# A change to a kernel

A Trainium2 kernel in raw Bass. Each change is traced through the code before it is run; then its result is given, and at the end why.

## The inputs

From the reference program:

~~~python
D_MODEL = 1024
BATCH = 1
SEQ = 128
DEPTH = 4
DEC_BATCH = 1
DEC_SEQ = 128
PAST_LEN = 128
GRID_W = 64
N_MIXERS = 4
N_LAYERS_FOURIER = (DEPTH + 3) // 4
N_LAYERS_NA = (DEPTH + 2) // 4
N_LAYERS_GMLP = (DEPTH + 1) // 4
N_LAYERS_SSD = DEPTH // 4
N_MOD = 6
EPS = 1e-6
NEG_INF = -1e30
FNET_GROUPS = 8
FNET_GROUP_DIM = D_MODEL // FNET_GROUPS
NA_HEADS = 16
NA_HEAD_DIM = D_MODEL // NA_HEADS
NA_WIN_ROWS_MAX = 8
NA_WIN_COLS = 16
NA_COL_BLOCK = 16
NA_COL_BAND = NA_COL_BLOCK + NA_WIN_COLS
CTX_Q_BLOCK = 128
GMLP_CHUNK = 128
GMLP_DFF = 2 * D_MODEL
GMLP_GROUPS = 8
GMLP_GROUP_DIM = GMLP_DFF // GMLP_GROUPS
SSD_D_INNER = 2 * D_MODEL
SSD_HEAD_DIM = 64
SSD_HEADS = SSD_D_INNER // SSD_HEAD_DIM
SSD_GROUPS = 8
SSD_STATE = 128
SSD_CONV = 4
SSD_CHUNK = 128
SSD_CONV_DIM = SSD_D_INNER + 2 * SSD_GROUPS * SSD_STATE
SSD_PROJ = SSD_D_INNER + SSD_CONV_DIM + 2 * SSD_HEADS
MOE_GROUPS = 4
MOE_EXPERTS_PER_GROUP = 4
MOE_EXPERTS = MOE_GROUPS * MOE_EXPERTS_PER_GROUP
~~~

The reference program's inputs, by name, type and shape:

~~~text
x_prompt: float32 [1, 128, 1024]
x_sample: float32 [1, 128, 1024]
cache_k: float32 [1, 1, 16, 128, 64]
cache_v: float32 [1, 1, 16, 128, 64]
state_ssm_fwd: float32 [1, 1, 32, 64, 128]
state_ssm_bwd: float32 [1, 1, 32, 64, 128]
c: float32 [1, 1024]
c_ctx: float32 [1024]
ada_w: float32 [4, 1024, 6144]
ada_b: float32 [4, 6144]
norm1_g: float32 [4, 1024]
norm2_g: float32 [4, 1024]
final_g: float32 [1024]
fnet_w_o: float32 [1, 1024, 1024]
na_w_qkv: float32 [1, 1024, 3072]
na_w_o: float32 [1, 1024, 1024]
na_rpb: float32 [1, 16, 15, 31]
gmlp_w_in: float32 [1, 1024, 4096]
gmlp_g_v: float32 [1, 2048]
gmlp_w_s: float32 [1, 8, 128, 128]
gmlp_b_s: float32 [1, 8, 128]
gmlp_w_out: float32 [1, 2048, 1024]
ssd_w_in: float32 [1, 1024, 6208]
ssd_conv_w: float32 [1, 4, 4096]
ssd_conv_b: float32 [1, 4096]
ssd_a_log: float32 [1, 2, 32]
ssd_dt_bias: float32 [1, 2, 32]
ssd_d_skip: float32 [1, 32]
ssd_g_norm: float32 [1, 2048]
ssd_w_out: float32 [1, 2048, 1024]
moe_w_gr: float32 [4, 1024, 4]
moe_b_gr: float32 [4, 4]
moe_w_er: float32 [4, 1024, 16]
moe_b_er: float32 [4, 16]
moe_w_gate: float32 [4, 16, 1024, 512]
moe_w_up: float32 [4, 16, 1024, 512]
moe_w_down: float32 [4, 16, 512, 1024]
~~~

## The kernel

This version passes the check below. Parts that the changes do not touch are left out, as marked.

~~~python
import numpy as np
import concourse.bass as bass
from concourse import mybir
from contextlib import ExitStack
FP32 = mybir.dt.float32
ALU = mybir.AluOpType
ACT = mybir.ActivationFunctionType
AX = mybir.AxisListType
P = 128
D = 1024
DC = D // P
S = 2
T = S * P
DEPTH = 4
EPS = 1e-6
RING = 4
SLOT_COLS = 512
NMOD = 6
HEADS = 16
HD = 64
E = 16
EG = 4
FF = 512
# ... lines 24 to 27 left out
SH = 32
# ... lines 29 to 38 stand in the diff
for _name, _w in VECS:
# ... lines 40 to 46 stand in the diff
    with ctx:
        def sb(name, shape):
            return ctx.enter_context(nc.sbuf_tensor(name, shape, FP32))
        def sem(name):
            return ctx.enter_context(nc.semaphore(name))
        ring = sb("ring", [P, RING, DC * SLOT_COLS])
        hid = sb("hid", [P, S, D])
        xn = sb("xn", [P, S, D])
        at = sb("at", [P, DC, T])
        gate = sb("gate", [P, 2, S, D])
        acc = sb("acc", [P, S, D])
        mats = sb("mats", [P, len(MATS), P])
        vecs = sb("vecs", [P, VEC_COLS])
        cond = sb("condT", [P, DC, S])
        modt = sb("modt", [P, NMOD * DC, S])
# ... lines 62 to 64 left out
        first = sb("first", [P, EG])
        finalg = sb("finalg", [P, D])
        stat = sb("stat", [P, 32])
        outtmp = sb("outtmp", [P, 2, SLOT_COLS])
# ... lines 69 to 75 stand in the diff
            assert at0 + n <= ARENA, (at0, n)
            v = arena[:, at0:at0 + n]
            if len(shape) == 2:
                v = v.rearrange("p (a b) -> p a b", a=shape[0])
# ... lines 80 to 87 stand in the diff
        kT = carve(2048, DC, T)
        vtok = carve(4096, S, D)
# ... lines 90 to 120 left out
        psum = ctx.enter_context(nc.psum_tensor("psum", [P, 8, 512], FP32))
        ps = [psum[:, i, :] for i in range(8)]
        def bank(i, *shape):
            v = ps[i][:, :int(np.prod(shape))]
            if len(shape) == 2:
                v = v.rearrange("p (a b) -> p a b", a=shape[0])
            elif len(shape) == 3:
                v = v.rearrange("p (a b c) -> p a b c", a=shape[0], b=shape[1])
            return v
        def vec(name):
            n, w = VEC_AT[name]
            return vecs[:, n:n + w]
        def mat(name):
            return mats[:, MAT_AT[name], :]
        def slot(k):
            return ring[:, k % RING, :].rearrange("p (c n) -> p c n", c=DC)
        def slot_down(k):
            return ring[:, k % RING, :].rearrange("p (c n) -> p c n", c=FF // P)
        full = [sem(f"ring_full{i}") for i in range(RING)]
        slot_done = sem("slot_done")
# ... lines 141 to 143 left out
        ada_ev = sem("ada_ev")
        gsc_ready = sem("gsc_ready")
        gate_mm, gate_ev = sem("gate_mm"), sem("gate_ev")
        sq_done, var_ready, rstd_ready, xn_ready = sem("sq_done"), sem("var_ready"), sem("rstd_ready"), sem("xn_ready")
        tr_mm, at_act, at_dve = sem("tr_mm"), sem("at_act"), sem("at_dve")
        o_mm, h_ready = sem("o_mm"), sem("h_ready")
# ... lines 150 to 157 stand in the diff
        kt_mm, kt_ev = sem("ktok_mm"), sem("ktok_ev")
        s_mm, nm_ready, e_ready, p_ready = sem("scores_mm"), sem("nmax_ready"), sem("exp_ready"), sem("prob_ready")
        t_mm, pt_ready, av_mm, ot_ready = sem("probT_mm"), sem("probT_ready"), sem("av_mm"), sem("oT_ready")
        m_mm, m_ev = sem("gmlp_mm"), sem("gmlp_ev")
        vsq, vvar, vrstd, vn_ready = sem("v_sq"), sem("v_var"), sem("v_rstd"), sem("vn_ready")
        sp_mm, sp_ev = sem("spatial_mm"), sem("gated_ready")
# ... lines 164 to 166 left out
        adt_ready, cum_mm, edec_ready = sem("adt_ready"), sem("cum_mm"), sem("edec_ready")
        z_mm, z_ev = sem("z_mm"), sem("z_ev")
        xt_mm, xt_ev, tt_ready = sem("xtok_mm"), sem("xtok_ev"), sem("tri_dt_ready")
        seg_mm, seg_ready, dec_ready, m_ready = sem("seg_mm"), sem("seg_ready"), sem("decay_ready"), sem("mix_ready")
        dtx_ready, yg_mm, y_done = sem("dtx_ready"), sem("yg_mm"), sem("y_done")
        off_ev, h0_in, st_out = sem("off_ev"), sem("h0_in"), sem("st_out")
# ... lines 173 to 184 stand in the diff
        block = ctx.enter_context(nc.Block())
        @block.sync
        def _(sp):
            def load(k, dst, src, i=None, per=0):
                if i is not None:
                    sp.wait_ge(slot_done, i * per + (k - RING + 1))
                elif k >= RING:
# ... lines 192 to 206 stand in the diff
                elif l == 1:
# ... lines 208 to 215 left out
                for q, it in enumerate(todo):
                    if it is None:
                        load(k + q, slot(k + q)[:, :, 0:64], block_of(a["ssd_w_in"][0], 0, slice(2 * D + XBC, 2 * D + XBC + 64)))
                    else:
                        w, r0, j = it
# ... lines 221 to 233 stand in the diff
            pool.dma_start(mats[:, :, :], a["mats"]).then_inc(consts_in, 16)
            pool.dma_start(hid[:, 0, :], a["x_prompt"][0]).then_inc(consts_in, 16)
            pool.dma_start(hid[:, 1, :], a["x_sample"][0]).then_inc(consts_in, 16)
            pool.dma_start(wr[:, :, :, 0:EG], a["wgr"]).then_inc(consts_in, 16)
            pool.dma_start(wr[:, :, :, EG:NR], a["wer"]).then_inc(consts_in, 16)
# ... lines 239 to 243 left out
            for n, l in enumerate(LAYERS):
# ... lines 245 to 262 left out
                if l == 3:
# ... lines 264 to 268 left out
                    for u in range(S * SG):
# ... lines 270 to 283 left out
                        else:
                            pool.wait_ge(off_ev, u + 1)
                            for d, name in enumerate(("new_state_ssm_fwd", "new_state_ssm_bwd")):
# ... lines 287 to 292 stand in the diff
            pool.wait_ge(fin_out, 16 * S)
            if 1 in LAYERS:
# ... lines 295 to 298 left out
        def _(pe):
            def arrive(k, i=None, per=0):
                if i is None:
                    pe.wait_ge(full[k % RING], 16 * (k // RING + 1))
                else:
                    pe.wait_ge(full[k % RING], i * (16 * per // RING) + 16 * (k // RING + 1))
            def dense_chan(k, m, dst, src=at, nk=DC):
                for c in range(nk):
                    last = nc.tensor.matmul(dst, slot(k)[:, c, m * P:(m + 1) * P], src[:, c, :],
                                            start=(c == 0), stop=(c == nk - 1))
                return last
# ... lines 310 to 314 left out
            def out_proj(n, k, src, halves):
                for j in range(2):
                    for kk in range(halves):
                        arrive(k)
                        for s in range(S):
                            last = dense_tok(k, s, ps[4 + 2 * j + s][:, :], src, kk * DC, DC, kk == 0, kk == halves - 1)
                            if kk == halves - 1 and s == 0:
# ... lines 322 to 327 stand in the diff
                    pe.wait_ge(xn_ready, S * t + s + 1)
                    for h in range(2):
                        for c in range(4):
                            last = nc.tensor.transpose(bank(2 * s + h, 4, P)[:, c, :],
                                                       xn[:, s, (4 * h + c) * P:(4 * h + c + 1) * P], mat("ident"))
                        last.then_inc(tr_mm, 1)
# ... lines 334 to 355 stand in the diff
# ... lines 356 to 383 left out
                            nc.tensor.matmul(dst, src[:, gi, 0, :], mat("seq_c"), start=True, stop=False)
                            last = nc.tensor.matmul(dst, src[:, gi, 1, :], mat("seq_ns"), start=False, stop=True)
# ... lines 386 to 414 left out
                            last = nc.tensor.transpose(bank(4 + h, 4, P)[:, c, :], kT[:, 4 * h + c, 0:P], mat("ident"))
# ... lines 416 to 532 left out
                        nc.tensor.transpose(ps[0][:, 0:P], xbcT[:, 2 * g, tok], mat("ident"))
                        nc.tensor.transpose(ps[0][:, P:2 * P], xbcT[:, 2 * g + 1, tok], mat("ident"))
                        nc.tensor.transpose(ps[0][:, 2 * P:3 * P], xbcT[:, 16 + g, tok], mat("ident"))
# ... lines 536 to 541 left out
                            nc.tensor.matmul(ps[1 + d][:, :], mat("ones"), ttri[:, d, :], start=True, stop=False)
# ... lines 543 to 580 left out
                for s in range(S):
                    for c in range(DC):
# ... lines 583 to 612 stand in the diff
            act.wait_ge(consts_in, 16 * 9)
            A(cond[:, :, :], vec("cond").rearrange("p (c s) -> p c s", s=S), ACT.Silu).then_inc(cond_ready, 1)
# ... lines 615 to 632 left out
            for n, l in enumerate(LAYERS):
# ... lines 634 to 751 left out
                norm(n, 1)
# ... lines 753 to 769 stand in the diff
            V = nc.vector
            count = [0]
            def link(ins):
# ... lines 773 to 781 stand in the diff
                link(V.tensor_scalar(stat[:, col_out:col_out + 1], stat[:, col_in:col_in + 1], 1.0 / width, EPS, ALU.mult, ALU.add))
                V.reciprocal(stat[:, col_out:col_out + 1], stat[:, col_out:col_out + 1]).then_inc(signal, 1)
# ... lines 784 to 805 left out
            def add_mixer(n, k_last):
                for j in range(2):
                    for s in range(S):
                        if s:
                            dve.wait_ge(slot_done, k_last[j] + 1)
                        else:
                            dve.wait_ge(o_mm, 2 * n + j + 1)
# ... lines 813 to 823 stand in the diff
                dve.wait_ge(route_mm, n + 1)
                link(V.tensor_tensor(rlog[:, :, :], bank(4, S, NR), rbias[:, l, :].unsqueeze(1).to_broadcast([P, S, NR]), ALU.add))
# ... lines 826 to 835 stand in the diff
                link(V.tensor_reduce(one(2), R(5), AX.X, ALU.max))
                V.tensor_tensor(R(6), R(5), one(2).to_broadcast([P, S, EG]), ALU.subtract).then_inc(rexp_in, 1)
# ... lines 838 to 845 left out
                link(V.tensor_reduce(one(5), R(12), AX.X, ALU.add))
# ... lines 847 to 866 stand in the diff
                                                  g.unsqueeze(2).to_broadcast([P, DC, S]), ALU.add, ALU.mult)
# ... lines 868 to 879 left out
                    link(V.tensor_tensor(rpb, rpb, mat("na_mask").unsqueeze(1).to_broadcast([P, HEADS, P]), ALU.add))
# ... lines 881 to 933 left out
                else:
# ... lines 935 to 973 left out
                    for u in range(S * SG):
# ... lines 975 to 1000 left out
                        if s == 1:
                            for d in range(2):
                                cols = slice(d * 256, (d + 1) * 256)
# ... lines 1004 to 1011 left out
                    for s in range(S):
                        dve.wait_ge(yrstd, s + 1)
# ... lines 1014 to 1049 stand in the diff
             "gmlp_w_in", "gmlp_b_s", "gmlp_w_out", "ssd_w_in", "ssd_a_log", "ssd_dt_bias", "ssd_d_skip", "ssd_w_out",
# ... lines 1051 to 1054 left out
def constant_matrices():
    i = np.arange(P)
    r, c = i[:, None], i[None, :]
    angle = 2 * np.pi * ((r * c) % P) / P
# ... lines 1059 to 1065 stand in the diff
def columns(x):
    return np.asarray(x).reshape(-1, P).T
def lay_out(x):
    x = {k: np.asarray(v) for k, v in x.items()}
    arrays = {k: np.ascontiguousarray(x[k]) for k in _AS_GIVEN}
    cond = np.stack([x["c_ctx"].reshape(DC, P), x["c"][0].reshape(DC, P)], 1)
# ... lines 1072 to 1098 left out
~~~

## The check

Each version is built for the chip and then run in the instruction-level simulator with its race detector on. The run must end, and the outputs must be finite and agree with the reference within bounds. A version can fail by a data race, a semaphore race, a deadlock, NaN or inf, wrong values, a read of memory that it has not written, or a refusal by the build. The simulator fills memory that was never written with NaN and refuses most reads of bytes that still belong to an earlier tile.

## Change 1, to the kernel above

~~~diff
--- before.py
+++ after.py
@@ -29,10 +29,12 @@
 XBC = 4096
 ARENA = 15616
 LAYERS = (0, 1, 2, 3)
-XU = 4
+XG = E // EG
 ADA_LOADS = NMOD * D // SLOT_COLS
 MIX_LOADS = {0: 2, 1: 8, 2: 12, 3: 17}
 MOE_LOADS = 3 * E
+PLAIN = ["G0", "U0", "G1", "U1", "D0", "G2", "U2", "D1", "G3", "U3", "D2", "D3"]
+MIXED = ["G0", "U0", "G1", "U1", "D0", "A0", "G2", "U2", "D1", "A1", "G3", "U3", "D2", "A2", "D3", "A3"]
 VECS = [("g1", DEPTH * DC), ("g2", DEPTH * DC), ("ada_b", DEPTH * NMOD * DC), ("cond", DC * S),
         ("gv", GDFF // P), ("gn", 2 * D // P), ("conv_w", 4 * XBC // P), ("conv_b", XBC // P)]
 VEC_AT, _n = {}, 0
@@ -40,7 +42,7 @@
     VEC_AT[_name] = (_n, _w)
     _n += _w
 VEC_COLS = _n
-MATS = ["ident", "ones", "t_le", "t_ge", "t_gt", "t_lt", "dft_c", "dft_s", "seq_c", "seq_ns", "na_mask"]
+MATS = ["ident", "ones", "t_le", "t_ge", "t_gt", "t_lt", "dft_c", "dft_s", "seq_c", "seq_ns", "na_mask", "iota"]
 MAT_AT = {m: i for i, m in enumerate(MATS)}
 def build(nc, a, o):
     ctx = ExitStack()
@@ -69,7 +71,9 @@
         rt = sb("rt", [P, 24, S, EG])
         rlog = sb("rlog", [P, S, NR])
         rsel = sb("rsel", [P, S, EG, EG])
-        comb = sb("comb", [P, S, E])
+        posr = sb("posr", [P, S + 1, EG])
+        ovi = ctx.enter_context(nc.sbuf_tensor("ovi", [P, 2], mybir.dt.int32))
+        ovs = sb("ovs", [P, 8, EG])
         arena = sb("arena", [P, ARENA])
         def carve(at0, *shape):
             n = int(np.prod(shape))
@@ -80,8 +84,15 @@
             elif len(shape) == 3:
                 v = v.rearrange("p (a b c) -> p a b c", a=shape[0], b=shape[1])
             return v
-        actT = carve(0, 4, T)
-        sgl = carve(1024, 4, T)
+        xg = carve(0, DC, P)
+        onehot = carve(1024, S, P)
+        ghT = carve(1280, EG + 1, T)
+        ysb = carve(2560, EG + 1, D)
+        sgl = carve(7680, 1, FF)
+        actv = carve(8192, 1, FF)
+        actT = carve(8704, FF // P, P)
+        wsl = carve(9216, EG + 1, XG)
+        wov = carve(9280, DC, SLOT_COLS)
         f1 = carve(0, 2, 512)
         ft = carve(1024, DC, T)
         qT = carve(0, DC, T)
@@ -150,8 +161,16 @@
         route_mm = sem("route_mm")
         rexp = sem("router_exp_ready")
         rexp_in = sem("router_exp_in")
-        g_mm, sg_ready, act_ready = sem("g_mm"), sem("sg_ready"), sem("act_ready")
-        y_mm, y_ev = sem("y_mm"), sem("y_ev")
+        tok_mm, tok_ev = sem("tok_mm"), sem("tok_ev")
+        pos_mm, oh_ready, ov_known = sem("pos_mm"), sem("group_onehot_ready"), sem("ov_known")
+        onehot_ready, gt_mm, gt_ev = sem("onehot_ready"), sem("gt_mm"), sem("gt_ev")
+        xg_mm, xg_act, xg_dve = sem("xg_mm"), sem("xg_act"), sem("xg_dve")
+        sg_ready, act_ready, actT_mm, actT_ev = sem("sg_ready"), sem("act_ready"), sem("actT_mm"), sem("actT_ev")
+        y_ev, out_mm = sem("y_ev"), sem("out_mm")
+        v_oh, v_gt, v_gt_ev, v_xg, v_xg_ev = sem("v_oh"), sem("v_gt"), sem("v_gt_ev"), sem("v_xg"), sem("v_xg_ev")
+        v_w, v_done, v_sg, v_act, v_t, v_t_ev = sem("v_w"), sem("v_done"), sem("v_sg"), sem("v_act"), sem("v_t"), sem("v_t_ev")
+        v_chain = sem("v_chain")
+        v_y_ev, v_out, v_added = sem("v_y_ev"), sem("v_out"), sem("v_added")
         dve_chain, pool_chain = sem("dve_chain"), sem("pool_chain")
         f1_mm, f1_ev, f2_mm, ft_ready = sem("f1_mm"), sem("f1_ev"), sem("f2_mm"), sem("ft_ready")
         qk_mm, qk_ev, v_mm, v_ev = sem("qk_mm"), sem("qk_ev"), sem("v_mm"), sem("v_ev")
@@ -173,12 +192,14 @@
         ysq, yvar, yrstd, yn_ready, yt_mm, yt_ev = (sem("y_sq"), sem("y_var"), sem("y_rstd"), sem("yn_ready"),
                                                      sem("yT_mm"), sem("yT_ready"))
         kv_out, fin_ready, fin_out = sem("kv_out"), sem("fin_ready"), sem("fin_out")
-        def ada_base(n):
-            return sum(ADA_LOADS + MIX_LOADS[x] + MOE_LOADS for x in LAYERS[:n])
+        def moe_loads(n):
+            return MOE_LOADS + (ADA_LOADS if n + 1 < len(LAYERS) else 0)
         def mix_base(n):
-            return ada_base(n) + ADA_LOADS
+            return ADA_LOADS + sum(MIX_LOADS[x] + moe_loads(i) for i, x in enumerate(LAYERS[:n]))
         def moe_base(n):
             return mix_base(n) + MIX_LOADS[LAYERS[n]]
+        def order(n, last):
+            return PLAIN if last or n + 1 == len(LAYERS) else MIXED
         def block_of(w, rows0, cols):
             return w[rows0:rows0 + D, cols].rearrange("(c p) n -> p c n", p=P)
         ctx.enter_context(nc.allow_non_contiguous_dma("small constants, weight blocks by rows"))
@@ -192,15 +213,9 @@
                     sp.wait_ge(slot_done, k - RING + 1)
                 sp.dma_start(dst, src).then_inc(full[k % RING], 16)
             for n, l in enumerate(LAYERS):
-                k = ada_base(n)
                 if n == 0:
                     for j in range(ADA_LOADS):
-                        load(k + j, slot(k + j), block_of(a["ada_w"][l], 0, slice(j * SLOT_COLS, (j + 1) * SLOT_COLS)))
-                else:
-                    with sp.Fori(0, ADA_LOADS // RING) as i:
-                        for j in range(RING):
-                            load(k + j, slot(k + j), block_of(
-                                a["ada_w"][l], 0, bass.ds(i * (RING * SLOT_COLS) + j * SLOT_COLS, SLOT_COLS)), i, RING)
+                        load(j, slot(j), block_of(a["ada_w"][l], 0, slice(j * SLOT_COLS, (j + 1) * SLOT_COLS)))
                 k = mix_base(n)
                 if l == 0:
                     todo = [(a["fnet_w_o"][0], 0, j) for j in range(2)]
@@ -221,13 +236,25 @@
                         load(k + q, slot(k + q), block_of(w, r0, slice(j * SLOT_COLS, (j + 1) * SLOT_COLS)))
                 assert len(todo) == MIX_LOADS[l]
                 k = moe_base(n)
-                with sp.Fori(0, E // XU) as i:
-                    for x in range(XU):
-                        for q, w in enumerate(("moe_w_gate", "moe_w_up", "moe_w_down")):
-                            kk = k + 3 * x + q
-                            rows = a[w][l].rearrange("e (c p) n -> e p c n", p=P)
-                            src = rows[bass.ds(i * XU + x, 1)].rearrange("o p c n -> p (o c) n")
-                            load(kk, slot_down(kk) if q == 2 else slot(kk), src, i, 3 * XU)
+                def group_loads(k, i, last):
+                    seq = order(n, last)
+                    for q, (what, x) in enumerate(seq):
+                        x = int(x)
+                        if what == "A":
+                            cols = bass.ds(i * (XG * SLOT_COLS) + x * SLOT_COLS, SLOT_COLS)
+                            src, dst = block_of(a["ada_w"][LAYERS[n + 1]], 0, cols), slot(k + q)
+                        else:
+                            w = a[{"G": "moe_w_gate", "U": "moe_w_up", "D": "moe_w_down"}[what]][l]
+                            rows = w.rearrange("e (c p) n -> e p c n", p=P)
+                            src = rows[bass.ds(i * XG + x, 1)].rearrange("o p c n -> p (o c) n")
+                            dst = slot_down(k + q) if what == "D" else slot(k + q)
+                        if last:
+                            load(k + q, dst, src)
+                        else:
+                            load(k + q, dst, src, i, len(seq))
+                with sp.Fori(0, EG - 1) as i:
+                    group_loads(k, i, False)
+                group_loads(k + (EG - 1) * len(order(n, False)), EG - 1, True)
         @block.gpsimd
         def _(pool):
             pool.dma_start(vecs[:, :], a["vecs"]).then_inc(consts_in, 16)
@@ -287,6 +314,20 @@
                                 pool.dma_start(
                                     o[name][0, 0, g * HPG:(g + 1) * HPG].rearrange("(a b) p n -> (b p) a n", a=2),
                                     stout[:, 0, d * 256:(d + 1) * 256].rearrange("p (a n) -> p a n", a=2)).then_inc(st_out, 16)
+                pool.wait_ge(ov_known, n + 1)
+                flag = pool.value_load(ovi[0:1, 0:1], min_val=0, max_val=1)
+                base = pool.value_load(ovi[0:1, 1:2], min_val=0, max_val=E - XG)
+                with pool.If(flag > 0):
+                    pool.wait_ge(v_oh, n + 1)
+                    for x in range(XG):
+                        for q, w in enumerate(("moe_w_gate", "moe_w_up", "moe_w_down")):
+                            if n or x or q:
+                                pool.wait_ge(v_done, 3 * (XG * n + x) + q)
+                            rows = a[w][l].rearrange("e (c p) n -> e p c n", p=P)[bass.ds(base + x, 1)]
+                            dst = wov if q < 2 else wov.rearrange("p c n -> p (c n)").rearrange("p (c n) -> p c n", c=FF // P)
+                            pool.dma_start(dst, rows.rearrange("o p c n -> p (o c) n")).then_inc(v_w, 16)
+                with pool.Else():
+                    pool.sem_inc(v_w, 16 * 3 * XG)
             for s in range(S):
                 pool.wait_ge(fin_ready, s + 1)
                 pool.dma_start(o["y_prompt" if s == 0 else "y_sample"][0], xn[:, s, :]).then_inc(fin_out, 16)
@@ -322,6 +363,12 @@
                                 last.then_inc(o_mm, 1)
                         last.then_inc(slot_done, 1)
                         k += 1
+            def ada_block(k, dst):
+                for m in range(4):
+                    for c in range(DC):
+                        last = nc.tensor.matmul(dst[:, m * S:(m + 1) * S], slot(k)[:, c, m * P:(m + 1) * P], cond[:, c, :],
+                                                start=(c == 0), stop=(c == DC - 1))
+                last.then_inc(slot_done, 1)
             def norm_transposes(n, which):
                 t = 2 * n + which
                 for s in range(S):
@@ -334,22 +381,11 @@
             pe.wait_ge(consts_in, 16 * 9)
             pe.wait_ge(cond_ready, 1)
             for n, l in enumerate(LAYERS):
-                k0 = ada_base(n)
-                def ada_slot(j, i=None):
-                    arrive(k0 + j, i, RING)
-                    dst = bank(j % 2, 4, S)
-                    for m in range(4):
-                        for c in range(DC):
-                            last = nc.tensor.matmul(dst[:, m, :], slot(k0 + j)[:, c, m * P:(m + 1) * P], cond[:, c, :],
-                                                    start=(c == 0), stop=(c == DC - 1))
-                    last.then_inc(slot_done, 1)
-                if n:
-                    pe.wait_ge(h_ready, 8 * n)
-                with pe.Fori(0, ADA_LOADS // RING) as i:
-                    for j in range(RING):
-                        pe.wait_ge(ada_ev, i * RING + (ADA_LOADS * n + j + 1))
-                        ada_slot(j, i)
-                pe.wait_ge(ada_ev, ADA_LOADS * (n + 1) + 2)
+                if n == 0:
+                    for j in range(ADA_LOADS):
+                        arrive(j)
+                        ada_block(j, bank(3, ADA_LOADS, 4 * S)[:, j, :])
+                pe.wait_ge(ada_ev, n + 1)
                 for q in range(8):
                     w, s, h = q // 4, (q // 2) % 2, q % 2
                     if q >= 2:
@@ -583,30 +619,148 @@
                         last = nc.tensor.matmul(bank(4, S, NR)[:, s, :], at[:, c, s * P:(s + 1) * P], wr[:, l, c, :],
                                                 start=(c == 0), stop=(c == DC - 1))
                 last.then_inc(route_mm, 1)
+                for s in range(S):
+                    for h in range(2):
+                        for c in range(4):
+                            last = nc.tensor.transpose(bank(2 * s + h, 4, P)[:, c, :], at[:, 4 * h + c, s * P:(s + 1) * P], mat("ident"))
+                        last.then_inc(tok_mm, 1)
+                pe.wait_ge(oh_ready, n + 1)
+                oh = [rt[:, 4, s, :] for s in range(S)]
+                nc.tensor.matmul(ps[5][:, 0:EG], mat("t_lt"), oh[0], start=True, stop=True)
+                nc.tensor.matmul(ps[5][:, EG:2 * EG], mat("t_lt"), oh[1], start=True, stop=False)
+                nc.tensor.matmul(ps[5][:, EG:2 * EG], mat("ones"), oh[0], start=False, stop=True)
+                nc.tensor.matmul(ps[5][:, 2 * EG:3 * EG], mat("ones"), oh[0], start=True, stop=False)
+                nc.tensor.matmul(ps[5][:, 2 * EG:3 * EG], mat("ones"), oh[1], start=False, stop=True).then_inc(pos_mm, 1)
+                def gather_rows(rows_done, places_done):
+                    for s in range(S):
+                        nc.tensor.transpose(ps[2][:, s * P:(s + 1) * P], onehot[:, s, :], mat("ident"))
+                    for s in range(S):
+                        last = nc.tensor.matmul(ps[2][:, T:T + XG], onehot[:, s, :], rt[:, 12, s, :], start=(s == 0), stop=(s == 1))
+                    last.then_inc(places_done, 1)
+                    for c in range(DC):
+                        for s in range(S):
+                            last = nc.tensor.matmul(bank(4 + c // 4, 4, P)[:, c % 4, :], xn[:, s, c * P:(c + 1) * P], onehot[:, s, :],
+                                                    start=(s == 0), stop=(s == 1))
+                        if c % 4 == 3:
+                            last.then_inc(rows_done, 1)
+                def gather(i):
+                    pe.wait_ge(onehot_ready, i + (EG * n + 1))
+                    pe.wait_ge(gt_ev, i + EG * n)
+                    if not (isinstance(i, int) and i == 0):
+                        pe.wait_ge(actT_ev, i * XG + (E * n - 1))
+                    gather_rows(xg_mm, gt_mm)
+                def rows_times(dst, blk, cols=slice(0, SLOT_COLS)):
+                    for c in range(DC):
+                        last = nc.tensor.matmul(dst, xg[:, c, :], blk[:, c, cols], start=(c == 0), stop=(c == DC - 1))
+                    return last
+                def act_transposes():
+                    for c in range(FF // P):
+                        last = nc.tensor.transpose(bank(2, 4, P)[:, c, :], actv[:, 0, c * P:(c + 1) * P], mat("ident"))
+                    return last
+                def down(blk, start, stop):
+                    for j in range(2):
+                        for c in range(FF // P):
+                            last = nc.tensor.matmul(ps[6 + j][:, :], actT[:, c, :], blk[:, c, j * SLOT_COLS:(j + 1) * SLOT_COLS],
+                                                    start=(start and c == 0), stop=(stop and c == FF // P - 1))
+                    return last
+                def group(k, i, last_group):
+                    seq = order(n, last_group)
+                    per = len(seq)
+                    ks = {w: k + q for q, w in enumerate(seq)}
+                    def at_hand(w):
+                        if last_group:
+                            arrive(ks[w])
+                        else:
+                            arrive(ks[w], i, per)
+                    def turned(x):
+                        return i * XG + (E * n + x)
+                    def gate_product(x):
+                        at_hand(f"G{x}")
+                        pe.wait_ge(sg_ready, turned(x))
+                        rows_times(ps[0][:, :], slot(ks[f"G{x}"])).then_inc(slot_done, 1)
+                    def up_product(x):
+                        at_hand(f"U{x}")
+                        pe.wait_ge(act_ready, turned(x))
+                        rows_times(ps[1][:, :], slot(ks[f"U{x}"])).then_inc(slot_done, 1)
+                    def transposes(x):
+                        pe.wait_ge(act_ready, turned(x + 1))
+                        if x == XG - 1:
+                            if not last_group:
+                                pe.wait_ge(gt_ev, i + (EG * n + 2))
+                            else:
+                                pe.wait_ge(actT_ev, turned(x))
+                        else:
+                            pe.wait_ge(actT_ev, turned(x))
+                            if x == 0:
+                                pe.wait_ge(gt_ev, i + (EG * n + 1))
+                        act_transposes().then_inc(actT_mm, 1)
+                    def down_product(x):
+                        at_hand(f"D{x}")
+                        pe.wait_ge(actT_ev, turned(x + 1))
+                        if x == 0:
+                            pe.wait_ge(y_ev, i + EG * n)
+                        down(slot_down(ks[f"D{x}"]), x == 0, x == XG - 1).then_inc(slot_done, 1)
+                    def ada_product(x):
+                        if f"A{x}" in ks:
+                            at_hand(f"A{x}")
+                            ada_block(ks[f"A{x}"], ps[3][:, bass.ds(i * (16 * S) + x * 4 * S, 4 * S)])
+                    pe.wait_ge(xg_act, i + (EG * n + 1))
+                    pe.wait_ge(xg_dve, i + (EG * n + 1))
+                    gate_product(0)
+                    up_product(0)
+                    for x in range(1, XG):
+                        gate_product(x)
+                        transposes(x - 1)
+                        up_product(x)
+                        down_product(x - 1)
+                        ada_product(x - 1)
+                    if not last_group:
+                        gather(i + 1)
+                    transposes(XG - 1)
+                    down_product(XG - 1)
+                    ada_product(XG - 1)
+                pe.wait_ge(tok_ev, 4 * (n + 1))
+                gather(0)
+                flag = pe.value_load(ovi[0:1, 0:1], min_val=0, max_val=1)
                 k = moe_base(n)
-                with pe.Fori(0, E // XU) as i:
-                    for x in range(XU):
-                        x0 = E * n + x
-                        for w in range(2):
-                            kk = k + 3 * x + w
-                            arrive(kk, i, 3 * XU)
-                            for h in range(2):
-                                pe.wait_ge(act_ready, i * (2 * XU) + (2 * x0 + h + 1))
-                                for m in range(2):
-                                    last = dense_chan(kk, 2 * h + m, bank(2 * w + h, 2, T)[:, m, :])
-                                last.then_inc(slot_done if h else g_mm, 1)
-                        kk = k + 3 * x + 2
-                        arrive(kk, i, 3 * XU)
-                        pe.wait_ge(act_ready, i * (2 * XU) + (2 * x0 + 4))
-                        for s in range(S):
-                            for j in range(2):
-                                b = 2 * s + j
-                                pe.wait_ge(y_ev, i * (4 * XU) + (4 * x0 + b + 1))
-                                for c in range(FF // P):
-                                    last = nc.tensor.matmul(ps[4 + b][:, :], actT[:, c, s * P:(s + 1) * P],
-                                                            slot_down(kk)[:, c, j * SLOT_COLS:(j + 1) * SLOT_COLS],
-                                                            start=(c == 0), stop=(c == FF // P - 1))
-                                last.then_inc(slot_done if b == 3 else y_mm, 1)
+                with pe.Fori(0, EG - 1) as i:
+                    group(k, i, False)
+                group(k + (EG - 1) * len(order(n, False)), EG - 1, True)
+                pe.wait_ge(y_ev, EG * (n + 1))
+                def scatter(groups, out_sem):
+                    for s in range(S):
+                        for j in range(2):
+                            for q, g in enumerate(groups):
+                                last = nc.tensor.matmul(ps[4 + 2 * s + j][:, :], ghT[:, g, s * P:(s + 1) * P],
+                                                        ysb[:, g, j * SLOT_COLS:(j + 1) * SLOT_COLS],
+                                                        start=(q == 0), stop=(q == len(groups) - 1))
+                            last.then_inc(out_sem, 1)
+                with pe.If(flag > 0):
+                    pe.wait_ge(v_oh, n + 1)
+                    gather_rows(v_xg, v_gt)
+                    pe.wait_ge(v_xg_ev, 2 * (n + 1))
+                    with pe.Fori(0, XG) as x:
+                        for q in range(2):
+                            pe.wait_ge(v_w, x * 48 + (16 * 12 * n + 16 * (q + 1)))
+                            rows_times(ps[q][:, :], wov).then_inc(v_done, 1)
+                        pe.wait_ge(v_act, x + (XG * n + 1))
+                        pe.wait_ge(v_gt_ev, n + 1)
+                        act_transposes().then_inc(v_t, 1)
+                        pe.wait_ge(v_t_ev, x + (XG * n + 1))
+                        pe.wait_ge(v_w, x * 48 + (16 * 12 * n + 48))
+                        if True:
+                            pe.wait_ge(v_y_ev, x + XG * n)
+                            down(wov.rearrange("p c n -> p (c n)").rearrange("p (c n) -> p c n", c=FF // P), True, True).then_inc(v_done, 1)
+                    pe.wait_ge(v_y_ev, XG * (n + 1))
+                    scatter([EG], v_out)
+                    pe.wait_ge(v_added, 4 * (n + 1))
+                with pe.Else():
+                    pe.sem_inc(v_gt, 1)
+                    pe.sem_inc(v_xg, 2)
+                    pe.sem_inc(v_done, 3 * XG)
+                    pe.sem_inc(v_t, XG)
+                    pe.sem_inc(v_out, 4)
+                scatter(range(EG), out_mm)
         @block.scalar
         def _(act):
             A = nc.scalar.activation
@@ -753,17 +907,64 @@
                 for r in range(2):
                     act.wait_ge(rexp_in, 2 * n + r + 1)
                     A(rt[:, 2 + 5 * r, :, :], rt[:, 1 + 5 * r, :, :], ACT.Exp).then_inc(rexp, 1)
+                def group(k, i, last_group):
+                    seq = order(n, last_group)
+                    ks = {w: k + q for q, w in enumerate(seq)}
+                    def product(w):
+                        if last_group:
+                            act.wait_ge(slot_done, ks[w] + 1)
+                        else:
+                            act.wait_ge(slot_done, i * len(seq) + (ks[w] + 1))
+                    def silu(x):
+                        product(f"G{x}")
+                        act.wait_ge(act_ready, i * XG + (E * n + x))
+                        A(sgl[:, 0, :], ps[0][:, :], ACT.Silu).then_inc(sg_ready, 1)
+                    def transposed(x):
+                        act.wait_ge(actT_mm, i * XG + (E * n + x + 1))
+                        A(actT[:, :, :], bank(2, 4, P), ACT.Copy).then_inc(actT_ev, 1)
+                    silu(0)
+                    for x in range(1, XG):
+                        silu(x)
+                        transposed(x - 1)
+                    if not last_group:
+                        gathered(i + 1)
+                    transposed(XG - 1)
+                    product("D3")
+                    A(ysb[:, bass.ds(i, 1), :].rearrange("p o (j n) -> p (o j) n", j=2), psum[:, 6:8, :], ACT.Copy).then_inc(y_ev, 1)
+                def gathered(i):
+                    act.wait_ge(gt_mm, i + (EG * n + 1))
+                    A(ghT[:, bass.ds(i, 1), :], ps[2][:, 0:T].unsqueeze(1), ACT.Copy)
+                    A(wsl[:, bass.ds(i, 1), :], ps[2][:, T:T + XG].unsqueeze(1), ACT.Copy).then_inc(gt_ev, 1)
+                    act.wait_ge(xg_mm, i * 2 + (2 * EG * n + 1))
+                    A(xg[:, 0:4, :], bank(4, 4, P), ACT.Copy).then_inc(xg_act, 1)
+                for s in range(S):
+                    for h in range(2):
+                        act.wait_ge(tok_mm, 4 * n + 2 * s + h + 1)
+                        A(xn[:, s, h * 512:(h + 1) * 512], ps[2 * s + h][:, :], ACT.Copy).then_inc(tok_ev, 1)
+                gathered(0)
+                flag = act.value_load(ovi[0:1, 0:1], min_val=0, max_val=1)
                 k = moe_base(n)
-                with act.Fori(0, E // XU) as i:
-                    for x in range(XU):
-                        x0 = E * n + x
-                        for h in range(2):
-                            if h:
-                                act.wait_ge(slot_done, i * (3 * XU) + (k + 3 * x + 1))
-                            else:
-                                act.wait_ge(g_mm, i * (2 * XU) + (2 * x0 + 1))
-                            act.wait_ge(act_ready, i * (2 * XU) + (2 * x0 + h + 1))
-                            A(sgl[:, 2 * h:2 * h + 2, :], bank(h, 2, T), ACT.Silu).then_inc(sg_ready, 1)
+                with act.Fori(0, EG - 1) as i:
+                    group(k, i, False)
+                group(k + (EG - 1) * len(order(n, False)), EG - 1, True)
+                with act.If(flag > 0):
+                    act.wait_ge(v_gt, n + 1)
+                    A(ghT[:, EG, :], ps[2][:, 0:T], ACT.Copy)
+                    A(wsl[:, EG, :], ps[2][:, T:T + XG], ACT.Copy).then_inc(v_gt_ev, 1)
+                    for h in range(2):
+                        act.wait_ge(v_xg, 2 * n + h + 1)
+                        A(xg[:, 4 * h:4 * h + 4, :], bank(4 + h, 4, P), ACT.Copy).then_inc(v_xg_ev, 1)
+                    with act.Fori(0, XG) as x:
+                        act.wait_ge(v_done, x * 3 + (3 * XG * n + 1))
+                        act.wait_ge(v_act, x + XG * n)
+                        A(sgl[:, 0, :], ps[0][:, :], ACT.Silu).then_inc(v_sg, 1)
+                        act.wait_ge(v_t, x + (XG * n + 1))
+                        A(actT[:, :, :], bank(2, 4, P), ACT.Copy).then_inc(v_t_ev, 1)
+                with act.Else():
+                    act.sem_inc(v_gt_ev, 1)
+                    act.sem_inc(v_xg_ev, 2)
+                    act.sem_inc(v_sg, XG)
+                    act.sem_inc(v_t_ev, XG)
             norm(len(LAYERS), 0)
         @block.vector
         def _(dve):
@@ -773,9 +974,6 @@
                 count[0] += 1
                 ins.then_inc(dve_chain, 1)
                 dve.wait_ge(dve_chain, count[0])
-            V.memset(stat[:, 24:25], 0.0).then_inc(ada_ev, 2)
-            V.memset(stat[:, 25:26], 0.0).then_inc(act_ready, 2)
-            V.memset(stat[:, 26:27], 0.0).then_inc(y_ev, 4)
             dve.wait_ge(consts_in, 16 * 9)
             dve.wait_ge(pool_chain, EG)
             def root_input(col_in, col_out, width, signal):
@@ -813,11 +1011,15 @@
                         cols = slice(j * 512, (j + 1) * 512)
                         link(V.tensor_tensor(outtmp[:, s, :], ps[4 + 2 * j + s][:, :], gate[:, 0, s, cols], ALU.mult))
                         V.tensor_tensor(hid[:, s, cols], hid[:, s, cols], outtmp[:, s, :], ALU.add).then_inc(h_ready, 1)
-            def first_of_max(vals, m, tmp, onehot):
+            def first_of_max(vals, m, tmp, onehot, signal=None):
                 link(V.tensor_tensor(tmp, vals, m.to_broadcast([P, S, EG]), ALU.is_equal))
                 link(V.tensor_tensor(tmp, tmp, first[:, :].unsqueeze(1).to_broadcast([P, S, EG]), ALU.mult))
                 link(V.tensor_reduce(m, tmp, AX.X, ALU.max))
-                link(V.tensor_tensor(onehot, tmp, m.to_broadcast([P, S, EG]), ALU.is_equal))
+                last = V.tensor_tensor(onehot, tmp, m.to_broadcast([P, S, EG]), ALU.is_equal)
+                if signal is None:
+                    link(last)
+                else:
+                    last.then_inc(signal, 1)
             def route(n, l):
                 R = lambda q: rt[:, q, :, :]
                 one = lambda q: rt[:, 16 + q, :, 0:1]
@@ -826,10 +1028,11 @@
                 gl = rlog[:, :, 0:EG]
                 link(V.tensor_reduce(one(0), gl, AX.X, ALU.max))
                 V.tensor_tensor(R(1), gl, one(0).to_broadcast([P, S, EG]), ALU.subtract).then_inc(rexp_in, 1)
-                first_of_max(gl, one(0), R(3), R(4))
+                first_of_max(gl, one(0), R(3), R(4), oh_ready)
                 dve.wait_ge(rexp, 2 * n + 1)
                 link(V.tensor_reduce(one(1), R(2), AX.X, ALU.add))
                 link(V.reciprocal(one(1), one(1)))
+                dve.wait_ge(oh_ready, n + 1)
                 link(V.tensor_tensor(rsel[:, :, :, :], rlog[:, :, EG:NR].rearrange("p s (g e) -> p s g e", g=EG),
                                      R(4).unsqueeze(3).to_broadcast([P, S, EG, EG]), ALU.mult))
                 link(V.tensor_reduce(R(5), rsel[:, :, :, :].rearrange("p s g e -> p s e g"), AX.X, ALU.add))
@@ -847,20 +1050,29 @@
                 link(V.reciprocal(one(5), one(5)))
                 link(V.tensor_tensor(one(5), one(5), one(1), ALU.mult))
                 link(V.tensor_tensor(R(12), R(12), one(5).to_broadcast([P, S, EG]), ALU.mult))
-                link(V.tensor_tensor(comb[:, :, :].rearrange("p s (g e) -> p s g e", g=EG),
-                                     R(4).unsqueeze(3).to_broadcast([P, S, EG, EG]),
-                                     R(12).unsqueeze(2).to_broadcast([P, S, EG, EG]), ALU.mult))
+                dve.wait_ge(pos_mm, n + 1)
+                link(V.tensor_copy(posr[:, :, :], bank(5, S + 1, EG)))
+                O = lambda q: ovs[:, q, :]
+                link(V.tensor_scalar(O(0), posr[:, S, :], float(P), None, ALU.is_gt))
+                link(V.tensor_tensor(O(1), O(0), first[:, :], ALU.mult))
+                link(V.tensor_reduce(O(2)[:, 0:1], O(0), AX.X, ALU.max))
+                link(V.tensor_reduce(O(2)[:, 1:2], O(1), AX.X, ALU.add))
+                link(V.tensor_scalar(O(2)[:, 2:3], O(2)[:, 0:1], float(EG), None, ALU.mult))
+                link(V.tensor_tensor(O(2)[:, 2:3], O(2)[:, 2:3], O(2)[:, 1:2], ALU.subtract))
+                link(V.tensor_scalar(O(2)[:, 1:2], O(2)[:, 2:3], float(XG), None, ALU.mult))
+                V.tensor_copy(ovi[:, :], O(2)[:, 0:2]).then_inc(ov_known, 1)
+            def build_onehot(n, i):
+                for s in range(S):
+                    last = V.tensor_scalar(onehot[:, s, :], mat("iota"), posr[:, s, bass.ds(i, 1)], rt[:, 4, s, bass.ds(i, 1)],
+                                           ALU.is_equal, ALU.mult)
+                last.then_inc(onehot_ready, 1)
             for n, l in enumerate(LAYERS):
-                k0 = ada_base(n)
-                ab = vec("ada_b")
-                with dve.Fori(0, ADA_LOADS // RING) as i:
-                    for j in range(RING):
-                        dve.wait_ge(slot_done, i * RING + (k0 + j + 1))
-                        V.tensor_tensor(
-                            modt[:, bass.ds(i * (RING * 4) + 4 * j, 4), :], bank(j % 2, 4, S),
-                            ab[:, bass.ds(i * (RING * 4) + (l * NMOD * DC + 4 * j), 4)].unsqueeze(2).to_broadcast([P, 4, S]),
-                            ALU.add).then_inc(ada_ev, 1)
-                dve.wait_ge(ada_ev, ADA_LOADS * (n + 1) + 2)
+                if n == 0:
+                    dve.wait_ge(slot_done, ADA_LOADS)
+                V.tensor_tensor(modt[:, :, :], bank(3, NMOD * DC, S),
+                                vec("ada_b")[:, l * NMOD * DC:(l + 1) * NMOD * DC].unsqueeze(2).to_broadcast([P, NMOD * DC, S]),
+                                ALU.add).then_inc(ada_ev, 1)
+                dve.wait_ge(ada_ev, n + 1)
                 for w in range(2):
                     g = vec("g1" if w == 0 else "g2")[:, l * DC:(l + 1) * DC]
                     last = V.scalar_tensor_tensor(gsc[:, w, :, :], modt[:, (3 * w + 1) * DC:(3 * w + 2) * DC, :], 1.0,
@@ -1014,36 +1226,85 @@
                         V.tensor_scalar(zs[:, s, :], zs[:, s, :], stat[:, 16 + s:17 + s], None, ALU.mult).then_inc(yn_ready, 1)
                     add_mixer(n, [k + 14, k + 16])
                 norm(n, 1)
-                link(V.memset(acc[:, :, :], 0.0))
                 route(n, l)
+                build_onehot(n, 0)
+                dve.wait_ge(ov_known, n + 1)
+                flag = dve.value_load(ovi[0:1, 0:1], min_val=0, max_val=1)
                 k = moe_base(n)
-                with dve.Fori(0, E // XU) as i:
-                    for x in range(XU):
-                        x0 = E * n + x
-                        for h in range(2):
-                            dve.wait_ge(sg_ready, i * (2 * XU) + (2 * x0 + h + 1))
-                            if h:
-                                dve.wait_ge(slot_done, i * (3 * XU) + (k + 3 * x + 2))
-                            else:
-                                dve.wait_ge(g_mm, i * (2 * XU) + (2 * x0 + 2))
-                            V.tensor_tensor(actT[:, 2 * h:2 * h + 2, :], sgl[:, 2 * h:2 * h + 2, :], bank(2 + h, 2, T),
-                                            ALU.mult).then_inc(act_ready, 1)
-                        for b in range(4):
-                            s, j = divmod(b, 2)
-                            if b == 3:
-                                dve.wait_ge(slot_done, i * (3 * XU) + (k + 3 * x + 3))
-                            else:
-                                dve.wait_ge(y_mm, i * (3 * XU) + (3 * x0 + b + 1))
-                            dve.wait_ge(y_ev, i * (4 * XU) + (4 * x0 + b + 1))
-                            part = acc[:, s, j * 512:(j + 1) * 512]
-                            V.scalar_tensor_tensor(part, ps[4 + b][:, :], comb[:, s, bass.ds(i * XU + x, 1)], part,
-                                                   ALU.mult, ALU.add).then_inc(y_ev, 1)
-                dve.wait_ge(y_ev, 4 * E * (n + 1) + 4)
-                for s in range(S):
-                    for j in range(2):
-                        cols = slice(j * 512, (j + 1) * 512)
-                        link(V.tensor_tensor(outtmp[:, j, :], acc[:, s, cols], gate[:, 1, s, cols], ALU.mult))
-                        V.tensor_tensor(hid[:, s, cols], hid[:, s, cols], outtmp[:, j, :], ALU.add).then_inc(h_ready, 1)
+                def gathered(i):
+                    dve.wait_ge(xg_mm, i * 2 + (2 * EG * n + 2))
+                    V.tensor_copy(xg[:, 4:8, :], bank(5, 4, P)).then_inc(xg_dve, 1)
+                def group(k, i, last_group):
+                    seq = order(n, last_group)
+                    ks = {w: k + q for q, w in enumerate(seq)}
+                    if not last_group:
+                        build_onehot(n, i + 1)
+                    for x in range(XG):
+                        dve.wait_ge(sg_ready, i * XG + (E * n + x + 1))
+                        if last_group:
+                            dve.wait_ge(slot_done, ks[f"U{x}"] + 1)
+                        else:
+                            dve.wait_ge(slot_done, i * len(seq) + (ks[f"U{x}"] + 1))
+                        if x or n:
+                            dve.wait_ge(actT_mm, i * XG + (E * n + x))
+                        V.scalar_tensor_tensor(actv[:, 0, :], sgl[:, 0, :], weight(i, x), ps[1][:, :], ALU.mult, ALU.mult)\
+                            .then_inc(act_ready, 1)
+                    if not last_group:
+                        gathered(i + 1)
+                def weight(i, x):
+                    return wsl[:, bass.ds(i, 1), x:x + 1].rearrange("p o x -> p (o x)")
+                gathered(0)
+                with dve.Fori(0, EG - 1) as i:
+                    group(k, i, False)
+                group(k + (EG - 1) * len(order(n, False)), EG - 1, True)
+                def add_moe(out_sem, base, signal):
+                    for s in range(S):
+                        for j in range(2):
+                            dve.wait_ge(out_sem, base + 2 * s + j + 1)
+                            cols = slice(j * 512, (j + 1) * 512)
+                            link(V.tensor_tensor(outtmp[:, j, :], ps[4 + 2 * s + j][:, :], gate[:, 1, s, cols], ALU.mult))
+                            V.tensor_tensor(hid[:, s, cols], hid[:, s, cols], outtmp[:, j, :], ALU.add).then_inc(signal, 1)
+                with dve.If(flag > 0):
+                    O = lambda q: ovs[:, q, :]
+                    ch = [n * 64]
+                    def vlink(ins):
+                        ch[0] += 1
+                        ins.then_inc(v_chain, 1)
+                        dve.wait_ge(v_chain, ch[0])
+                    vlink(V.tensor_tensor(ovs[:, 4:6, :], posr[:, 0:S, :], O(0).unsqueeze(1).to_broadcast([P, S, EG]), ALU.mult))
+                    vlink(V.tensor_tensor(ovs[:, 6:8, :], rt[:, 4, :, :], O(0).unsqueeze(1).to_broadcast([P, S, EG]), ALU.mult))
+                    vlink(V.tensor_reduce(O(3)[:, 0:2], ovs[:, 4:6, :], AX.X, ALU.add))
+                    vlink(V.tensor_reduce(O(3)[:, 2:4], ovs[:, 6:8, :], AX.X, ALU.add))
+                    vlink(V.tensor_scalar(O(3)[:, 0:2], O(3)[:, 0:2], -float(P), None, ALU.add))
+                    vlink(V.memset(ysb[:, EG, :], 0.0))
+                    dve.wait_ge(y_ev, EG * (n + 1))
+                    for s in range(S):
+                        last = V.tensor_scalar(onehot[:, s, :], mat("iota"), O(3)[:, s:s + 1], O(3)[:, 2 + s:3 + s],
+                                               ALU.is_equal, ALU.mult)
+                    last.then_inc(v_oh, 1)
+                    with dve.Fori(0, XG) as x:
+                        dve.wait_ge(v_sg, x + (XG * n + 1))
+                        dve.wait_ge(v_gt_ev, n + 1)
+                        dve.wait_ge(v_done, x * 3 + (3 * XG * n + 2))
+                        dve.wait_ge(v_t, x + XG * n)
+                        V.scalar_tensor_tensor(actv[:, 0, :], sgl[:, 0, :], wsl[:, EG, bass.ds(x, 1)], ps[1][:, :], ALU.mult, ALU.mult)\
+                            .then_inc(v_act, 1)
+                        dve.wait_ge(v_done, x * 3 + (3 * XG * n + 3))
+                        dve.wait_ge(v_y_ev, x + XG * n)
+                        ys = ysb[:, EG, :].rearrange("p (j n) -> p j n", j=2)
+                        V.tensor_tensor(ys, ys, psum[:, 6:8, :], ALU.add).then_inc(v_y_ev, 1)
+                    add_moe(v_out, 4 * n, v_added)
+                    dve.wait_ge(v_added, 4 * (n + 1))
+                    vlink(V.tensor_copy(O(3), O(0)))
+                    V_LINKS = ch[0] - n * 64
+                    V.nop().then_inc(v_chain, 64 - V_LINKS)
+                with dve.Else():
+                    dve.sem_inc(v_oh, 1)
+                    dve.sem_inc(v_act, XG)
+                    dve.sem_inc(v_y_ev, XG)
+                    dve.sem_inc(v_added, 4)
+                    dve.sem_inc(v_chain, 64)
+                add_moe(out_mm, 4 * n, h_ready)
                 dve.wait_ge(h_ready, 8 * (n + 1))
             norm(len(LAYERS), 0)
 _AS_GIVEN = ["x_prompt", "x_sample", "cache_v", "ada_w", "final_g", "fnet_w_o", "na_w_qkv", "na_w_o",
@@ -1059,7 +1320,7 @@
     grid_w, win = 64, 16
     qc, kc = r % grid_w, c % grid_w
     w0 = np.clip(qc - win // 2, 0, grid_w - win)
-    m = {"ident": r == c, "ones": r >= 0 * c, "t_le": r <= c, "t_ge": r >= c, "t_gt": r > c, "t_lt": r < c,
+    m = {"iota": c + 0 * r, "ident": r == c, "ones": r >= 0 * c, "t_le": r <= c, "t_ge": r >= c, "t_gt": r > c, "t_lt": r < c,
          "dft_c": np.cos(angle), "dft_s": np.sin(angle), "seq_c": np.cos(angle) / P, "seq_ns": -np.sin(angle) / P,
          "na_mask": np.where((kc >= w0) & (kc < w0 + win), 0.0, -1e30)}
     return np.ascontiguousarray(np.stack([np.broadcast_to(m[k], (P, P)).astype(np.float32) for k in MATS], 1))
~~~

### Trace

1. Hunks in order.
- Constants: `XU` goes, `XG`=4, `PLAIN` and `MIXED` load orders, `MATS` gains "iota".
- Buffers: `comb` goes. `posr`, `ovi` (int32) and `ovs` come, and the arena gets MoE views up to `wov`.
- Semaphores: `g_mm`, `y_mm` go. tok, pos, gather, actT, out and `v_*` semaphores come.
- Load counts: `ada_base` goes, `mix_base` is rewritten.
- SP: Ada loads are interleaved in MoE groups.
- Pool: `pool.If(flag > 0)` loads overflow weights.
- PE: `ada_block` uses bank 3; gather, group, scatter and an If/Else are added.
- ACT: tok copies, group, If/Else.
- DVE: the three `stat` memsets and the `acc` memset go; `route` computes places and overflow; group, If/Else and `add_moe` are added.
- Host: the iota matrix.

2. Space. `wov` is 9280 + 8·512 = 13376 ≤ 15616. `mats` grows 512 bytes and `posr`/`ovs` 176, against 128 for `comb`. The growth is small.

3. Do loads and consumption agree? PE runs G0 U0, then G1 U1 D0 A0, G2 U2 D1 A1, G3 U3 D2 A2, and D3 A3. That is `MIXED`, 16 entries. `PLAIN` is the same without A. Layer 0 has 3·16 + 12 = 60 loads, and `moe_loads` gives 48 + 12 = 60. Both lengths are multiples of RING, so slot numbers hold across trips. For i=1 with per=16, `arrive` adds 16·16/4 = 64, which is four more fills of each slot. Closed.

4. Ada in bank 3. The tok transposes of s=1, h=1 also use bank 3, but `pe.wait_ge(tok_ev, 4 * (n + 1))` precedes the first group. Column offsets are i·32 + x·8, at most 88, so 12 blocks fill 96 columns. Each accumulation group ends before the next `start`; the Trainium skill's PSUM page says a start clears bits, not data. DVE reads bank 3 in the next layer after out_mm, which follows all A blocks on PE. Closed.

5. Routing. `first_of_max` with `oh_ready` is followed by `dve.wait_ge(oh_ready, n + 1)` before `R(4)` is used. `ps[5]` holds three closed groups and is read after `pos_mm`. Gather rewrites banks 4 and 5 only after `onehot_ready`, issued after the linked `posr` copy. At most one group of 256 tokens can exceed 128, so one `base` suffices.

6. Group pipeline in layer 0. Could DVE overwrite `actv` early at i=1, x=0, where `if x or n` skips the wait? It waits for slot_done of that trip's U0, which PE issues after trip 0's transposes(3). The skill's TensorE page says matmuls complete in program order. It closes. At i=2, x=2, the waits are act_ready ≥ 10 for silu, sg_ready ≥ 11 and actT_mm ≥ 10, all produced earlier.
Bank 2: gather(i+1) waits actT_ev ≥ 4i + 3, so the third transpose has been copied out; transposes(3) waits gt_ev ≥ i + 2. Neither depends on itself. `xg` is rewritten after `xg_mm`, which follows G3 and U3 on PE. In the last group gather is skipped and transposes(3) waits actT_ev ≥ 15. Banks 6 and 7 restart after `y_ev`. Closed.

7. Removed `stat` memsets. They gave ada_ev +2, act_ready +2 and y_ev +4. The new waits are `ada_ev, n + 1`, act_ready from 0 and `y_ev, i + EG * n`, so no offset is left over.

8. The conditionals. The flag is a run-time value: `O(0)` is 1 only for a group with more than 128 of the 256 tokens. Each Else must supply the increments that later code expects. PE's Else gives v_gt 1, v_xg 2, v_done 12, v_t 4, v_out 4. ACT's gives v_gt_ev 1, v_xg_ev 2, v_sg 4, v_t_ev 4. Pool's gives v_w 192. These match their If sides.
DVE's If side gives v_oh 1, v_act 4, v_y_ev 4, v_added 4 and v_chain 64: seven `vlink` calls, then `V.nop().then_inc(v_chain, 64 - V_LINKS)` with 57. The Else repeats all five.

9. Does DVE's If side increment anything else? It calls `add_moe(v_out, 4 * n, v_added)`. That body has `link(V.tensor_tensor(outtmp[:, j, :], ...))` for two s and two j, so four links. `link` is not `vlink`: it runs `count[0] += 1`, `ins.then_inc(dve_chain, 1)` and `dve.wait_ge(dve_chain, count[0])`. `count` is a Python list advanced while the code is generated, whichever branch runs on the chip. So the If body raises `count` by 4, while dve_chain rises by 4 only if the branch is taken. The Else lists v_oh, v_act, v_y_ev, v_added and v_chain, and no dve_chain.

10. Numbers for layer 0 with flag 0. Let c be `count[0]` before the If, equal to dve_chain at that point. After generation of the If body count is c+4. DVE takes Else and dve_chain stays c. The following `add_moe(out_mm, 4 * n, h_ready)` issues its first link: count c+5, the product raises dve_chain to c+1, and DVE waits for c+5.
Can another engine supply the other four? The printed uses of `dve_chain` are DVE's own `link`. Later DVE links sit behind this wait in DVE's stream. DVE never issues the `hid` additions, so h_ready stops short of 8 and the rest of the kernel cannot advance.

11. With the flag at 1, the counts agree in that layer. The hang is avoided only if every one of the four layers has a group above 128 tokens. The average is 64 per group, so at least one layer without overflow is to be expected, though the data are not printed.

12. Remaining places. `ovi` is rewritten in layer n+1 while Pool's `value_load` of layer n has no printed acknowledgement; Pool's mixer lines are left out, as are its waits before writing arena regions that MoE now uses. PE and ACT read `ovi` after onehot_ready or what follows it, which DVE raises after the `ovi` copy. Any hazard over `ovi` or those arena regions comes at a layer change, later than a hang in layer 0.

13. Weighing. The four unmatched dve_chain increments stop DVE on every schedule in the first layer whose overflow branch is not taken, most likely layer 0. The possible Pool races are uncertain and later. The forecast is a hang at the wait in `link` inside the second `add_moe`.

Verdict before the run: it deadlocks (chance of passing: 5 in 100).

### Result

The version deadlocked.

~~~text
DeadlockException: Deadlock detected!
simulate(): machine quiescent with 62 timeline(s) still parked — deadlock:
  core 0 I-224: parked on SemWait { wait: SyncWait { sync_type: semaphore, id: 104, ant_name: Some("slot_done"), wait_mode: sem_ge_imm, wait_value: Some(75), wait_reg: None }, receive_overhead_ns: 0 }
  core 0 I-2474: parked on SemWait { wait: SyncWait { sync_type: semaphore, id: 110, ant_name: Some("ada_ev"), wait_mode: sem_ge_imm, wait_value: Some(2), wait_reg: None }, receive_overhead_ns: 29 }
  core 0 I-6723: parked on SemWait { wait: SyncWait { sync_type: semaphore, id: 112, ant_name: Some("gate_mm"), wait_mode: sem_ge_imm, wait_value: Some(9), wait_reg: None }, receive_overhead_ns: 8 }
[cut]
~~~

## Trying a fix

Steps 9 and 10 found it. PE has left layer 0 and parks on `ada_ev` ≥ 2, SP on `slot_done` ≥ 75 (load 78, after 74 consumed), and `gate_mm` ≥ 9 follows. The cut message hides DVE's wait. Its Else owes `dve_chain` four increments.

~~~diff
--- before.py
+++ after.py
@@ -1305,4 +1305,5 @@
                     dve.sem_inc(v_added, 4)
                     dve.sem_inc(v_chain, 64)
+                    dve.sem_inc(dve_chain, 4)
                 add_moe(out_mm, 4 * n, h_ready)
                 dve.wait_ge(h_ready, 8 * (n + 1))
~~~

Both branches now raise `dve_chain` by 4, the amount by which the code generation raises `count[0]`, so the next link waits for c+5 and gets it. The increment follows every earlier link's wait on DVE. The other branch totals already match. What remains is what the hang hid: Pool's read of `ovi`, which has no printed acknowledgement, and arena regions shared with left-out mixer transfers in layers 1 to 3. Chance of passing: 66 in 100.

The patched version passed the check.

The pass bears out that four missing `dve_chain` increments held DVE. The patch cures the fault: the skipped branch now ends where `count[0]` stands. It adds no wait and gives up no part of the change. `add_moe` could instead take `vlink` inside the If, and the nop's remainder would absorb four links. The patched version was not run on a chip.

## Why change 1 failed

Both branches must leave each semaphore at the value that the waits generated after them assume. The rule comes from the code: `count` advances in Python as instructions are generated, while `dve_chain` advances only when they run. Before the change the links of the MoE part were unconditional, so the two could not part. A chip would stall too whenever the If is skipped, by the same counts.

The trace in hindsight. Steps 9 and 10 decided it. The run also settles what step 13 called most likely, a stop in layer 0: PE has issued its layer-0 products and waits for the first sum of layer 1. With the flag at 1 the counts of step 11 agree and DVE would have gone on, so the flag was 0 there. Step 12 leaned on left-out Pool mixer lines. It also took PE's and ACT's reads of `ovi` as ordered because `onehot_ready` is raised after the `ovi` copy; that copy is unlinked, so this rests on DVE's completion order. The patched version adds no wait for `ov_known` on PE or ACT and no acknowledgement of Pool's read, and the check passed it with its race detector on. So neither doubt stood behind this failure; the effect on a chip was not run.

To carry over. When a helper that advances a generation-time semaphore count is called inside a run-time branch, check that each branch, nested helpers included, leaves the semaphore at the count from which the later waits are generated. Equal increments in both branches are not enough when the helper is called in both, since the Python count then advances twice.
